# A change to a kernel

A Trainium2 kernel in raw Bass. Each change is traced through the code before it is run; then its result is given, and at the end why.

## The inputs

From the reference program:

~~~python
D_MODEL = 1024
BATCH = 1
SEQ = 256
DEPTH = 2
N_META = 16
CONV_GROUPS = 8
CONV_GROUP_DIM = 64
D_CONV = CONV_GROUPS * CONV_GROUP_DIM
CONV_WIDTH = 3
MLA_HEADS = 8
QK_NOPE = 64
QK_ROPE = 32
V_HEAD = 64
Q_LORA = 256
KV_LORA = 128
D_MLA = MLA_HEADS * V_HEAD
ROPE_BASE = 10000.0
Q_BLOCK = 128
NEG_INF = -1e30
D_FF = 2816
N_BRANCH = 2
ALPHA = (2 * DEPTH) ** 0.25
BETA = (8 * DEPTH) ** -0.25
LN_EPS = 1e-5
RMS_EPS = 1e-6
IN_SPLITS = (D_CONV, D_CONV, D_CONV, Q_LORA, KV_LORA, QK_ROPE, D_MODEL, D_MODEL)
D_IN = sum(IN_SPLITS)
CHUNK = 64
N_BRANCH_2 = 3
POOL_GROUPS = 4
POOL_GW = 128
POOL_W = POOL_GROUPS * POOL_GW
POOL_WINDOWS = (2, 4, 8, 16)
ML_HEADS = 4
ML_DH = 128
ML_W = ML_HEADS * ML_DH
CONV_W = 4
FOX_HEADS = 8
FOX_DH = 64
FOX_W = FOX_HEADS * FOX_DH
N_EXPERTS = 8
TOP_K = 2
D_FF_EXPERT = 3584
MOE_BLOCK = 128
NORM_EPS = 1e-6
IN_SIZES = (POOL_W, ML_W, ML_W, ML_W, ML_W, ML_HEADS, ML_HEADS, FOX_W, FOX_W, FOX_W, FOX_HEADS, N_BRANCH_2 * D_MODEL)
def setup_inputs(seed=0):
    out = dict(first_inputs(seed))
    for name, value in second_inputs(seed + 1).items():
        if name != "x":
            out[name + "_2"] = value
    return out
def setup_inputs(seed=0):
    import zlib
    import numpy as np
    out = dict(_drawn_inputs(seed))
    spreads = {}
    factors = {'mix_b_gate': 8.0,
     'q_norm_g': 8.0,
     'kv_norm_g': 6.786,
     'ml_b_i_2': 64.0,
     'moe_b_router_2': 3.671}
    for name, (base, spread) in spreads.items():
        noise = np.random.default_rng([zlib.crc32(name.encode()), seed]).standard_normal(out[name].shape)
        drawn = base * np.exp(spread * noise) if base else spread * noise
        out[name] = __import__('jax').numpy.asarray(drawn.astype(out[name].dtype))
    for name, factor in factors.items():
        out[name] = (out[name] * factor).astype(out[name].dtype)
    return out
~~~

## The kernel

This version passes the check below. Parts that the changes do not touch are left out, as marked.

~~~python
from contextlib import ExitStack
import numpy as np
import concourse.bass as bass
from concourse import mybir
F32 = mybir.dt.float32
F16 = mybir.dt.float16
U32 = mybir.dt.uint32
I32 = mybir.dt.int32
ALU = mybir.AluOpType
ACT = mybir.ActivationFunctionType
AX = mybir.AxisListType
P = 128
D = 1024
KC = D // P
SEQ = 256
META = 16
T1 = SEQ + META
T2 = SEQ
DEPTH = 2
# ... lines 20 to 37 left out
DOWN_COLS = 256
# ... lines 39 to 43 left out
        self.first, self.units, self.size, self.base, self.after, self.gates = first, units, size, base, after, gates
# ... lines 45 to 48 left out
    for name, units, size, who, outputs, up in rows:
# ... lines 50 to 78 left out
S1, L_UNITS, L_VEC, L_ACT, L_GATES = schedule(ROWS1, 0, 0, 0, 0, [UNIT, UNIT])
# ... lines 80 to 88 left out
C1 = {"ln_g": 0, "ln_b": 24, "gate_b": 48, "conv": 64, "q_g": 76, "kv_g": 78}
N1 = 79
C2 = {"mix_g": 0, "pool_s": 8, "conv": 12, "ml_g": 44, "ffn_g": 48}
# ... lines 92 to 97 left out
def over_units(eng, phase, quads, body, loop=True):
# ... lines 99 to 107 left out
def over_units_ahead(eng, phase, quads, split, take, loop=True):
# ... lines 109 to 130 left out
def allocate(nc, ctx):
    k = Core()
    def sb(name, shape, dt):
        return ctx.enter_context(nc.sbuf_tensor(name, shape, dt))
    def sem(name):
        return ctx.enter_context(nc.semaphore(name))
# ... lines 137 to 140 left out
    k.x_hi = sb("x_hi", [P, KC, T1], F16)
    k.x_lo = sb("x_lo", [P, KC, T1], F16)
    k.sq = sb("sq", [P, KC, T1], F32)
# ... lines 144 to 174 left out
    k.tmp = sb("tmp", [P, 3, T1], F32)
# ... lines 176 to 189 left out
    k.rstd = sb("rstd", [P, 2, T1], F32)
# ... lines 191 to 217 left out
    k.col = sb("col", [P, N1], F32)
    k.rows2 = sb("rows2", [N2, DEPTH, P], F32)
    k.col2 = sb("col2", [P, DEPTH, N2], F32)
# ... lines 221 to 225 left out
    k.mean_w = sb("mean_w", [P, P], F32)
    k.ones = sb("ones", [P, P], F32)
    k.cos = sb("cos", [P, T1], F32)
    k.sin = sb("sin", [P, T1], F32)
    k.rot = sb("rot", [P, ROPE], F32)
    k.place = sb("place", [ROPE, 2, QK], F32)
# ... lines 232 to 237 stand in the diff
    k.hi_ready = sem("hi_ready")
    k.parts_ready = sem("parts_ready")
    k.unit_done = sem("unit_done")
    k.vec_evac = sem("vec_evac")
    k.act_evac = sem("act_evac")
# ... lines 243 to 247 left out
    k.vec_turned = sem("vec_turned")
    k.vec_ready = sem("vec_ready")
    k.tokens_loaded = sem("tokens_loaded")
# ... lines 251 to 256 stand in the diff
    k.ln_centered = sem("ln_centered")
    k.ln_squared = sem("ln_squared")
    k.ln_var = sem("ln_var")
# ... lines 260 to 294 left out
    k.rms_squared = sem("rms_squared")
# ... lines 296 to 333 left out
def sp_program(sp, k, i, out):
    def slot(g, q, shape_a, src_a, shape_b=None, src_b=None):
        s = g % SLOTS
        sp.wait_ge(k.parts_ready, q * SLOTS + (g + 1))
        lo = 0
        for (c, n), src in ((shape_a, src_a), (shape_b, src_b)):
            dst = k.w32[:, s, lo:lo + c * n].rearrange("p (c n) -> p c n", n=n)
# ... lines 341 to 344 left out
    def up(phase, q, w_gate, w_up, gate0, up0):
        def unit(trip, j, g, q):
            u = (trip * SLOTS + j) * P
            slot(g, q, (KC, P), chunks(w_gate, 0, KC, u + gate0, P), (KC, P), chunks(w_up, 0, KC, u + up0, P))
        over_units(sp, phase, q, unit)
# ... lines 350 to 358 left out
    def wide(phase, q, w, col):
        def unit(trip, j, g, q):
            c = col(trip, j)
            slot(g, q, (KC // 2, 256), chunks(w, 0, KC // 2, c, 256), (KC // 2, 256), chunks(w, KC // 2, KC // 2, c, 256))
        over_units(sp, phase, q, unit)
    def part(phase, first, units):
        return Phase(phase.first + first, units, phase.size, 0, [], 0)
    with sp.Fori(0, DEPTH) as l:
# ... lines 367 to 370 left out
        win = S1["win"]
# ... lines 372 to 389 left out
    for l in range(DEPTH):
# ... lines 391 to 401 left out
        def branch2(trip, j, g, q):
            m = (trip * SLOTS + j) * P
            slot(g, q, (4, P), chunks(i["w_br_pool_2"][l], 0, 4, m, P), (4, P), chunks(i["w_br_ml_2"][l], 0, 4, m, P))
            dst = k.w32[:, g % SLOTS, 8 * P:12 * P].rearrange("p (c n) -> p c n", n=P)
            sp.dma_start(dst, chunks(i["w_br_fox_2"][l], 0, 4, m, P)).then_inc(k.fox_loaded[g % SLOTS], 16)
# ... lines 407 to 411 left out
    def moe_round(r):
        with sp.Fori(0, EXPERTS) as e:
# ... lines 414 to 417 left out
            def unit(trip, j, g, q):
                c, col = n * j, trip * DOWN_COLS
# ... lines 420 to 427 left out
def act_program(act, k, i, out):
    def split(g, q, size):
# ... lines 430 to 436 left out
        act.activation(k.w_hi[:, s, 0:size], k.w32[:, s, 0:size], ACT.Copy, scale=WS).then_inc(k.hi_ready, 1)
    def unit_used(g, q):
        act.wait_ge(k.unit_done, q * SLOTS + (g + 1 + SLOTS))
    def up(phase, q, vec0, gates0, t):
        def take(trip, j, g, q):
            o = trip * SLOTS + j
            unit_used(g, q)
            act.wait_ge(k.vec_evac, vec0 + o + (phase.base + 1))
            act.activation(k.silu[:, j % 2, 0:t], k.ps[:, 2 * (j % 2), 0:t], ACT.Silu, scale=UNW).then_inc(k.silu_ready, 1)
# ... lines 446 to 465 stand in the diff
        def copy(h):
            act.wait_ge(k.pt_written, items0 + nb * (h + 1))
            if h >= 2:
                act.wait_ge(k.heads_summed, heads0 + h - 1)
            if last_rows:
                act.activation(k.pt[:, h % 2, 0:416], k.ps[:, 6 + h % 2, 0:416], ACT.Copy)
                act.activation(k.pt[0:last_rows, h % 2, 416:432], k.ps[0:last_rows, 6 + h % 2, 416:432], ACT.Copy).then_inc(k.pt_ready, 1)
            else:
                act.activation(k.pt[:, h % 2, 0:384], k.ps[:, 6 + h % 2, 0:384], ACT.Copy).then_inc(k.pt_ready, 1)
# ... lines 475 to 489 left out
    for dst, src in ((k.ident, "c_ident"), (k.tri, "c_tri"), (k.ntri, "c_ntri"), (k.mask, "c_mask"), (k.rot, "c_rot")):
        act.dma_start(dst[:, :], i[src]).then_inc(k.const_loaded, 16)
        n_const += 1
    act.dma_start(k.tokens[0:META, 0, :], i["meta_tokens"]).then_inc(k.tokens_loaded, 16)
    act.dma_start(k.tokens[:, 1:3, :], i["x"][0].rearrange("(b p) d -> p b d", p=P)).then_inc(k.tokens_loaded, 16)
    for dst, src in ((k.cos[64:96, :], i["c_cos"]), (k.sin[64:96, :], i["c_sin"]), (k.place[:, :, :], i["c_place"]),
# ... lines 496 to 501 left out
        act.dma_start(dst, src).then_inc(k.const_loaded, 16)
        n_const += 1
    for name, c0, n in (("ml_b_i_2", 0, 4), ("ml_b_f_2", 4, 4), ("fox_b_f_2", 8, 8)):
        act.dma_start(k.gbias[:, :, c0:c0 + n], i[name].rearrange("(a l) n -> a l n", a=1).broadcast_to([P, DEPTH, n])).then_inc(k.const_loaded, 16)
        n_const += 1
    assert n_const == N_CONST
    for name, n in (("mix_g", 8), ("pool_s", 4), ("ml_g", 4), ("ffn_g", 8)):
        src = {"mix_g": "mix_norm_g_2", "pool_s": "pool_scale_2", "ml_g": "ml_norm_g_2", "ffn_g": "ffn_norm_g_2"}[name]
        act.dma_start(k.rows2[C2[name]:C2[name] + n, :, :], i[src].rearrange("l (c p) -> c l p", p=P)).then_inc(k.rows2_loaded, 16)
    for l in range(DEPTH):
        act.dma_start(k.rows2[C2["conv"]:C2["conv"] + 32, l, :], i["ml_conv_w_2"][l].rearrange("k (c p) -> (k c) p", p=P)).then_inc(k.rows2_loaded, 16)
    for c in range(KC):
# ... lines 514 to 520 stand in the diff
    cp.then_inc(k.cols2_ready, 1)
    split(0, 0, UNIT)
    split(1, 0, UNIT)
    with act.Fori(0, DEPTH) as l:
        q, vec0, act0, gates0 = l * (L_UNITS // SLOTS), l * L_VEC, l * L_ACT, l * L_GATES
        act.wait_ge(k.vec_turned, l + 1)
        for name, src, n in (("ln_g", i["ln_g"][l].rearrange("i (c p) -> (i c) p", p=P), 24),
                             ("ln_b", i["ln_b"][l].rearrange("i (c p) -> (i c) p", p=P), 24),
# ... lines 529 to 532 left out
            act.dma_start(k.rows[C1[name]:C1[name] + n, :], src).then_inc(k.vec_loaded, 16)
        up(S1["up1"], q, vec0, gates0 + S1["up1"].gates, T1)
        ahead_only(S1["down1"], q)
# ... lines 536 to 542 stand in the diff
            if u < 8:
                act.activation(k.mix1[:, 2 * u:2 * u + 2, :], k.ps[:, b:b + 2, 0:T1], ACT.Copy, scale=UNW).then_inc(k.act_evac, 1)
            else:
                for c in range(2):
                    n = 2 * (u - 8) + c
                    a = act.activation(k.mix1[:, 16 + n, :], k.ps[:, b + c, 0:T1], ACT.Sigmoid, scale=UNW,
                                       bias=k.col[:, C1["gate_b"] + n:C1["gate_b"] + n + 1])
                a.then_inc(k.act_evac, 1)
        win = S1["win"]
        for u in range(win.units):
# ... lines 553 to 556 left out
        act.activation(k.sq[:, 0:3, :], k.mix1[:, 12:15, :], ACT.Square).then_inc(k.lat_squared, 1)
        act.wait_ge(k.lat_mean, l + 1)
        act.activation(k.std[:, 0, :], k.ps[:, 4, 0:T1], ACT.Sqrt, bias=k.eps[:, 1:2], scale=float(D) / 256)
        act.activation(k.std[:, 1, :], k.ps[:, 5, 0:T1], ACT.Sqrt, bias=k.eps[:, 1:2], scale=float(D) / 128).then_inc(k.lat_std, 1)
        act.wait_ge(k.lat_normed, l + 1)
        act.activation(k.y_hi[:, 2, 0:3, :], k.sq[:, 3:6, :], ACT.Copy).then_inc(k.lat_hi, 1)
# ... lines 563 to 565 left out
        for u, (name, n_out) in enumerate((("uq", 2), ("uq", 2), ("uk", 4), ("uv", 3))):
            g = S1["uq"].first + u
            split(g + AHEAD, q, later[u])
            for o in range(n_out):
# ... lines 570 to 575 left out
                if name == "uq":
                    h = 4 * u + 2 * o
                    a = act.activation(k.qf[0:QK, h:h + 2, :], k.ps[0:QK, b:b + 2, 0:T1], ACT.Copy, scale=UNW)
                elif name == "uk":
                    a = act.activation(k.kf[0:NOPE, 2 * o:2 * o + 2, :], k.ps[0:NOPE, b:b + 2, 0:T1], ACT.Copy, scale=UNW)
                else:
                    n = QB1[o][1]
                    a = act.activation(k.vt1[0:n, o, :], k.ps[0:n, b, :], ACT.Copy, scale=UNW)
                a.then_inc(k.act_evac, 1)
        heads(l * 24, l * 8, QB1, HEADS1, softmax_exp, META)
        for c in range(4):
            act.wait_ge(k.heads_summed, l * 8 + 2 * c + 2)
# ... lines 588 to 601 stand in the diff
        def take_values(trip, j, g, q):
            unit_used(g, q)
            b = 2 * (j % 2)
            act.activation(k.vtok[:, :, 256 * j:256 * j + 256], k.ps[:, b:b + 2, 0:256], ACT.Copy, scale=UNW).then_inc(k.act_evac, 1)
        over_units_ahead(act, s["values"], 0, split, take_values)
        def take_small(trip, j, g, q):
            unit_used(g, q)
            act.activation(k.gp[:, :, :], k.ps[:, 0:2, 0:16], ACT.Copy, scale=UNW).then_inc(k.act_evac, 1)
        over_units_ahead(act, s["small"], 0, split, take_small)
        def take_plain(trip, j, g, q):
# ... lines 612 to 614 left out
            act.activation(k.mix2[:, bass.ds(c, 2), :], k.ps[:, b:b + 2, 0:T2], ACT.Copy, scale=UNW).then_inc(k.act_evac, 1)
# ... lines 616 to 621 left out
        act.activation(k.ge[:, :, :], k.gl[:, :, :], ACT.Ln, bias=1.0).then_inc(k.gate_ln, 1)
        def take_gated(trip, j, g, q):
# ... lines 624 to 626 left out
            act.activation(k.mix2[:, bass.ds(c, 2), :], k.ps[:, b:b + 2, 0:T2], ACT.Sigmoid, scale=UNW).then_inc(k.act_evac, 1)
# ... lines 628 to 633 left out
        for o in range(2):
# ... lines 635 to 637 left out
            a.then_inc(k.act_evac, 1)
# ... lines 639 to 642 left out
        act.activation(k.sq[:, 0:4, 0:T2], k.ps[:, 0:4, 0:T2], ACT.Square).then_inc(k.ml_squared, 1)
        act.wait_ge(k.ml_mean, l + 1)
        act.activation(k.sq[:, 4:8, 0:T2], k.ps[:, 4:6, :].rearrange("p b (h t) -> p (b h) t", t=T2), ACT.Sqrt, bias=k.eps[:, 1:2],
                       scale=float(D) / P).then_inc(k.ml_std, 1)
        act.wait_ge(k.ml_ready, l + 1)
        act.activation(k.y_hi[:, 1, :, 0:T2], k.sq[:, 0:4, 0:T2], ACT.Copy).then_inc(k.ml_hi, 1)
        heads(i0 + 8, h0 + ML_HEADS, QB2, FOX_HEADS, softmax_exp, 0)
        for c in range(4):
            act.wait_ge(k.heads_summed, h0 + ML_HEADS + 2 * c + 2)
            act.activation(k.y_hi[:, 2, c, 0:T2], k.ps[:, c, 0:T2], ACT.Copy).then_inc(k.y_hi_ready, 1)
        ahead_only(s["branch"], 0)
        ahead_only(s["wout"], 0)
        act.wait_ge(k.vec_evac, s["wout"].base + 4 + 2)
# ... lines 656 to 659 left out
    act.dma_start(k.final_g, i["final_norm_g_2"].rearrange("(a n) -> a n", a=1).broadcast_to([P, D])).then_inc(k.final_g_loaded, 16)
    act.wait_ge(k.xt_turned, 1)
    act.activation(k.xt_hi[:, :, :], k.ps[:, 0:4, :].rearrange("p (b c) n -> p b (c n)", b=2), ACT.Copy).then_inc(k.xt_hi_ready, 1)
    act.wait_ge(k.lg_ready, 1)
    act.activation(k.rt[:, :, 1], k.rt[:, :, 0], ACT.Exp).then_inc(k.lg_exped, 1)
    def take_gathered(n):
        act.wait_ge(k.hi_gathered, n + 1)
        act.activation(k.x_hi[:, :, 0:P], k.ps[:, 2:4, :].rearrange("p b (c s) -> p (b c) s", s=P), ACT.Copy).then_inc(k.xe_hi_ready, 1)
    def expert(r, e, sched, last):
# ... lines 669 to 673 left out
        def take_block(trip, j, g, q):
            if (trip, j) == HI_TAKEN and not last:
                take_gathered(n + 1)
            if j == DOWN_GROUPS - 1:
                unit_used(g, q)
                act.activation(k.d_hi, k.ps[:, trip % 2, 0:DOWN_COLS], ACT.Copy, scale=k.gate_now[:, 0:1]).then_inc(k.down_hi_ready, 1)
# ... lines 680 to 699 left out
    act.activation(k.ms[:, :, 1], k.ms[:, :, 0], ACT.Sqrt, bias=k.eps[:, 1:2], scale=1.0 / D).then_inc(k.final_std, 1)
# ... lines 701 to 704 left out
def vec_program(vec, k, i, out):
    def split(g, q, size):
        s = g % SLOTS
        vec.wait_ge(k.hi_ready, q * SLOTS + (g + 1))
        vec.scalar_tensor_tensor(k.w_lo[:, s, 0:size], k.w32[:, s, 0:size], WS, k.w_hi[:, s, 0:size],
                                 ALU.mult, ALU.subtract).then_inc(k.parts_ready, 1)
# ... lines 711 to 714 left out
    def up(phase, q, gates0, t, factor):
        def take(trip, j, g, q):
            o, b = trip * SLOTS + j, j % 2
            vec.wait_ge(k.silu_ready, gates0 + o + (phase.gates + 1))
            vec.wait_ge(k.ff_ready, gates0 + o + (phase.gates + 1))
            vec.scalar_tensor_tensor(k.prod[:, b, 0:t], k.silu[:, b, 0:t], factor * UNW, k.ps[:, 2 * b + 1, 0:t],
                                     ALU.mult, ALU.mult).then_inc(k.vec_evac, 1)
        over_units_ahead(vec, phase, q, split, take)
    def down(phase, q, add):
        def take(trip, j, g, q):
            if (j % 2) == 1:
                unit_used(g, q)
                add(trip * 2 + j // 2, k.ps[:, 2 * (j // 2), :])
        over_units_ahead(vec, phase, q, split, take)
# ... lines 729 to 763 stand in the diff
        for n in range(items + 1):
            if n < items:
                vec.wait_ge(k.scored, items0 + n + 1)
# ... lines 767 to 776 left out
    def softmax_norm(b, queries, keys):
        vec.reciprocal(k.stat[0:queries, b, 2:3], k.stat[0:queries, b, 1:2])
        vec.drain()
        vec.tensor_scalar(k.pr[0:queries, b, 0:keys], k.pr[0:queries, b, 0:keys], k.stat[0:queries, b, 2:3], None, ALU.mult).then_inc(k.probs_ready, 1)
    def mla_mask(h, j, b, first, queries, keys):
        vec.scalar_tensor_tensor(k.sc[0:queries, b, 0:keys], k.ps[0:queries, 4 + b, 0:keys], QK ** -0.5,
                                 k.mask[0:queries, 256 - first:256 - first + keys], ALU.mult, ALU.add)
        softmax_max(b, queries, keys)
    vec.memset(k.mean_w[:, :], 1.0 / D)
    vec.memset(k.ones[:, :], 1.0)
    vec.memset(k.eps[:, 0:1], LN_EPS * WS * WS)
    vec.memset(k.eps[:, 1:2], RMS_EPS).then_inc(k.consts_set, 1)
    vec.sem_inc(k.parts_ready, SLOTS)
    vec.sem_inc(k.unit_done, SLOTS)
    vec.sem_inc(k.vec_evac, 2)
    vec.sem_inc(k.vec_turned, 1)
# ... lines 793 to 800 stand in the diff
    split(1, 0, UNIT)
# ... lines 802 to 809 stand in the diff
        vec.wait_ge(k.lat_std, l + 1)
        vec.reciprocal(k.rstd[:, :, :], k.std[:, :, :])
        vec.drain()
        for c in range(3):
            a = vec.scalar_tensor_tensor(k.sq[:, 3 + c, :], k.mix1[:, 12 + c, :], k.col[:, C1["q_g"] + c:C1["q_g"] + c + 1],
                                         k.rstd[:, c // 2, :], ALU.mult, ALU.mult)
        a.then_inc(k.lat_normed, 1)
        vec.wait_ge(k.lat_hi, l + 1)
        vec.tensor_tensor(k.y_lo[:, 2, 0:3, :], k.sq[:, 3:6, :], k.y_hi[:, 2, 0:3, :], ALU.subtract).then_inc(k.lat_ready, 1)
# ... lines 819 to 823 left out
        vec.tensor_tensor(k.kf[r, :, :], k.tmp[r, 0:1, :].broadcast_to([ROPE, HEADS1, T1]),
                          k.tmp[r, 1:2, :].broadcast_to([ROPE, HEADS1, T1]), ALU.add).then_inc(k.k_full, 1)
# ... lines 826 to 828 left out
        vec.wait_ge(k.act_evac, l * L_ACT + (S1["uq"].base + 4 + 2))
        vec.tensor_tensor(k.rope_a[r, :, :], k.qf[r, :, :], k.cos[r, :].unsqueeze(1).broadcast_to([ROPE, HEADS1, T1]), ALU.mult)
        for n in range(2):
            vec.drain()
            vec.wait_ge(k.q_turned, l * 2 + n + 1)
            vec.tensor_tensor(k.sq[r, 0:4, :], k.ps[r, 4:8, 0:T1], k.sin[r, :].unsqueeze(1).broadcast_to([ROPE, 4, T1]), ALU.mult).then_inc(k.q_rot_used, 1)
# ... lines 835 to 842 left out
        def take_branch(trip, j, g, q):
# ... lines 844 to 846 left out
            vec.scalar_tensor_tensor(k.tmp[:, 1:2, :], k.ps[:, b + 1:b + 2, 0:T1], UNW, k.mix1[:, bass.ds(m + 24, 1), :],
                                     ALU.mult, ALU.mult).then_inc(k.vec_evac, 1)
            vec.drain()
            vec.tensor_tensor(k.tmp[:, 2:3, :], k.tmp[:, 0:1, :], k.tmp[:, 1:2, :], ALU.add)
            vec.drain()
            vec.tensor_copy(k.x_hi[:, bass.ds(m, 1), :], k.tmp[:, 2:3, :])
            vec.drain()
            vec.tensor_tensor(k.x_lo[:, bass.ds(m, 1), :], k.tmp[:, 2:3, :], k.x_hi[:, bass.ds(m, 1), :], ALU.subtract).then_inc(k.merged_ready, 1)
        over_units_ahead(vec, S1["branch"], q, split, take_branch)
        def take_wo(trip, j, g, q):
            c, b = (trip * SLOTS + j) * 2, 2 * (j % 2)
# ... lines 858 to 874 stand in the diff
        vec.tensor_tensor(k.gx[:, :, :], k.gp[:, :, :], k.gbias[:, l, :].unsqueeze(1).broadcast_to([P, 2, 16]), ALU.add).then_inc(k.small_ready, 1)
        ahead_only(s["plain"], 0)
        vec.wait_ge(k.gate_ln, l + 1)
        vec.scalar_tensor_tensor(k.lf[:, :, :], k.gx[:, :, 4:16], 0.0, k.ge[:, :, 4:16], ALU.min, ALU.subtract).then_inc(k.lf_ready, 1)
# ... lines 879 to 886 left out
        def ml_mask(h, j, b, first, queries, keys):
# ... lines 888 to 891 left out
            vec.tensor_scalar(k.stat[:, b, 1:2], k.stat[:, b, 0:1], k.cum[:, j, h:h + 1], -1.0, ALU.max, ALU.mult).then_inc(k.masked, 1)
        def ml_norm(b, queries, keys):
# ... lines 894 to 902 left out
            vec.tensor_scalar(pr, pr, k.stat[:, b, 6:7], None, ALU.mult).then_inc(k.probs_ready, 1)
# ... lines 904 to 917 left out
        vec.tensor_tensor(k.sq[:, 0:4, 0:T2], k.sq[:, 0:4, 0:T2], k.mix2[:, 20:24, :], ALU.mult).then_inc(k.ml_ready, 1)
        vec.wait_ge(k.ml_hi, l + 1)
        vec.tensor_tensor(k.y_lo[:, 1, :, 0:T2], k.sq[:, 0:4, 0:T2], k.y_hi[:, 1, :, 0:T2], ALU.subtract).then_inc(k.ml_parts, 1)
        heads(i0 + 2 * ML_HEADS, QB2, FOX_HEADS, fox_mask, softmax_norm)
        vec.wait_ge(k.act_evac, s["group"].base + 2 + 2)
# ... lines 923 to 925 left out
        for c in range(4):
            vec.wait_ge(k.y_hi_ready, (DEPTH + l) * 4 + c + 1)
            a = vec.tensor_tensor(k.y_lo[:, 2, c, 0:T2], k.ps[:, c, 0:T2], k.y_hi[:, 2, c, 0:T2], ALU.subtract)
        a.then_inc(k.y_ready, 1)
        def take_branch2(trip, j, g, q):
# ... lines 931 to 935 left out
            a.then_inc(k.vec_evac, 1)
# ... lines 937 to 941 left out
            vec.tensor_copy(k.x_hi[:, bass.ds(m, 1), 0:T2], k.prod[:, 1:2, 0:T2])
            vec.drain()
            vec.tensor_tensor(k.x_lo[:, bass.ds(m, 1), 0:T2], k.prod[:, 1:2, 0:T2], k.x_hi[:, bass.ds(m, 1), 0:T2], ALU.subtract).then_inc(k.merged_ready, 1)
        over_units_ahead(vec, s["branch"], 0, split, take_branch2)
        def take_wout(trip, j, g, q):
            c, b = (trip * SLOTS + j) * 2, 2 * (j % 2)
            unit_used(g, q)
            x = k.h[:, bass.ds(c, 2), META:T1]
# ... lines 950 to 956 stand in the diff
    vec.memset(k.zeros, 0.0).then_inc(k.zeros_set, 1)
    vec.wait_ge(k.routed, 1)
    vec.tensor_tensor(k.lg[:, :, :], k.ps[:, 4, 0:2 * EXPERTS].rearrange("p (b e) -> p b e", e=EXPERTS),
                      k.rb[:, :].unsqueeze(1).broadcast_to([P, 2, EXPERTS]), ALU.add)
# ... lines 961 to 966 left out
    vec.tensor_tensor(k.rt[:, :, 0], k.top[:, :, 1], k.top[:, :, 0], ALU.subtract).then_inc(k.lg_ready, 1)
# ... lines 968 to 971 left out
        for n, dst in enumerate((k.ga, k.gb)):
            vec.tensor_scalar(dst[:, b, :], k.eidx[:, :], k.topf[:, b, n:n + 1], None, ALU.is_equal)
    vec.drain()
    vec.tensor_tensor(k.member[:, :, :], k.ga[:, :, :], k.gb[:, :, :], ALU.add).then_inc(k.member_ready, 1)
# ... lines 976 to 988 left out
    vec.tensor_tensor(k.sel[:, :, :], k.member[:, :, :], k.ps[:, 5, 0:2 * EXPERTS].rearrange("p (b e) -> p b e", e=EXPERTS), ALU.mult).then_inc(k.sel_ready, 1)
    vec.wait_ge(k.xt_hi_ready, 1)
    vec.tensor_tensor(k.xt_lo[:, :, :], k.ps[:, 0:4, :].rearrange("p (b c) n -> p b (c n)", b=2), k.xt_hi[:, :, :], ALU.subtract).then_inc(k.xt_ready, 1)
    def dispatch(r):
# ... lines 993 to 998 left out
        vec.tensor_scalar(k.to_token[:, :, :], spread, -float(P * r), k.slot_col[:, 0:1], ALU.add, ALU.is_equal).then_inc(k.choice_ready, 1)
# ... lines 1000 to 1007 left out
    def take_gathered(n):
        vec.wait_ge(k.lo_gathered, n + 1)
        vec.tensor_copy(k.x_lo[:, :, 0:P], k.ps[:, 2:4, :].rearrange("p b (c s) -> p (b c) s", s=P)).then_inc(k.xe_ready, 1)
# ... lines 1011 to 1042 left out
def pool_program(pool, k, i, out):
    def up(phase, vec0, t, a_hi, a_lo):
        def take(trip, j, g, q):
            o, b = trip * SLOTS + j, j % 2
            pool.wait_ge(k.vec_evac, vec0 + o + (phase.base + 2 + 1))
            pool.sem_inc(k.pool_steps, 1)
            pool.tensor_copy(a_hi[:, bass.ds(o, 1), :], k.prod[:, b:b + 1, 0:t])
            pool.drain()
            pool.tensor_tensor(a_lo[:, bass.ds(o, 1), :], k.prod[:, b:b + 1, 0:t], a_hi[:, bass.ds(o, 1), :], ALU.subtract).then_inc(k.ff_ready, 1)
        over_units(pool, phase, 0, take)
# ... lines 1053 to 1055 left out
    with pool.Fori(0, DEPTH) as l:
# ... lines 1057 to 1073 left out
        pool.tensor_tensor(k.y_lo[:, 0, :, :], c_acc, k.y_hi[:, 0, :, :], ALU.subtract).then_inc(k.conv_ready, 1)
        up(S1["up2"], l * L_VEC, T1, k.a_hi1, k.a_lo1)
    for l in range(DEPTH):
        s = S20 if l == 0 else S21
        pool.wait_ge(k.act_evac, s["plain"].base + 10 + 2)
# ... lines 1079 to 1120 left out
    def moe_round(r):
        with pool.Fori(0, EXPERTS) as e:
            up(SE["up"], (e + r * EXPERTS) * EC, P, k.a_hi3, k.a_lo3)
# ... lines 1124 to 1127 left out
        moe_round(1)
def pe_program(pe, k, i, out):
    def parts(acc, w_hi, w_lo, x_hi, x_lo, first, last):
# ... lines 1131 to 1138 stand in the diff
    def stand_alone():
        pe.sem_inc(k.pe_steps, 1)
    def weights(g, q):
        pe.wait_ge(k.parts_ready, q * SLOTS + (g + 1 + SLOTS))
# ... lines 1143 to 1155 stand in the diff
        half = fc // 2
        def unit(trip, j, g, q):
            second = j % 2
            weights(g, q)
            pe.wait_ge(k.ff_ready, gates + (2 + (1 + second) * half))
            if not second:
                pe.wait_ge(k.vec_evac, vec0 + (trip * 2 + j // 2) + (phase.base + 1))
# ... lines 1163 to 1189 stand in the diff
        nb = len(qb)
        items = heads * nb
        def turn(n):
# ... lines 1193 to 1226 left out
    for c in range(KC):
        if c >= 4:
            pe.wait_ge(k.turned_out, c - 3)
        for b, (at, n) in enumerate(((0, META), (META, P), (META + P, P))):
# ... lines 1231 to 1234 left out
    for l in range(DEPTH):
        a = pe.transpose(k.ps[:, 6, l * N2:(l + 1) * N2], k.rows2[:, l, :], k.ident[0:N2, 0:N2])
    a.then_inc(k.cols2_turned, 1)
# ... lines 1238 to 1253 stand in the diff
        pe.matmul(k.ps[:, 5, 0:T1], k.mean_w[:, :], k.sq[:, 2, :], start=True, stop=True).then_inc(k.lat_mean, 1)
        for n in range(2):
            a = pe.matmul(k.ps[0:QK, 6 + n, 0:T1], k.place[:, n, :], k.mix1[0:ROPE, 15, :], start=True, stop=True)
        a.then_inc(k.kr_placed, 1)
        pe.wait_ge(k.lat_ready, l + 1)
        x_hi, x_lo = k.y_hi[:, 2], k.y_lo[:, 2]
        o = 0
        def acc_free(o):
            pe.wait_ge(k.act_evac, act0 + (S1["uq"].base + o + 1))
# ... lines 1263 to 1283 left out
        for b, (first, n, _) in enumerate(QB1):
            acc_free(o)
            acc, t = k.ps[0:n, 2 * (o % 2), :], slice(first, first + n)
# ... lines 1287 to 1291 left out
        pe.wait_ge(k.act_evac, act0 + (S1["uq"].base + 4 + 2))
# ... lines 1293 to 1310 left out
        stand_alone()
        def branch(trip, j, g, q):
            s, b = g % SLOTS, 2 * (j % 2)
            weights(g, q)
            pe.wait_ge(k.vec_evac, vec0 + (trip * SLOTS + j) + (S1["branch"].base + 1))
            for n in range(2):
                a = chain(k.ps[:, b + n, 0:T1], s, [(n * 512 + c * P, P, c) for c in range(4)], k.y_hi[:, n], k.y_lo[:, n])
            a.then_inc(k.unit_done, 1)
        over_units(pe, S1["branch"], q, branch)
# ... lines 1320 to 1336 stand in the diff
            weights(g, q)
# ... lines 1338 to 1343 stand in the diff
            tok = slice(t * P, (t + 1) * P)
            pe.matmul(acc, k.x_hi[:, kc, tok], k.w_hi[:, st, c:c + n], start=first, stop=False)
            pe.matmul(acc, k.x_lo[:, kc, tok], k.w_hi[:, st, c:c + n], start=False, stop=False)
            return pe.matmul(acc, k.x_hi[:, kc, tok], k.w_lo[:, st, c:c + n], start=False, stop=last)
# ... lines 1348 to 1350 left out
        pe.wait_ge(k.act_evac, s["small"].base + 2)
# ... lines 1352 to 1356 left out
        pe.wait_ge(k.act_evac, s["plain"].base + 2)
# ... lines 1358 to 1373 left out
        def spread(r, b, keys, log_i):
            for c in range(keys // P):
                col = lambda x, n: x[:, c, n:n + 1].broadcast_to([P, P])
                a = pe.matmul(k.ps[:, 4 + b, 256 + c * P:256 + keys], col(k.lf, r), k.ntri[:, 0:keys - c * P], start=c == 0,
                              stop=not log_i and c == keys // P - 1)
            if log_i:
                for c in range(keys // P):
                    col = lambda x, n: x[:, c, n:n + 1].broadcast_to([P, P])
# ... lines 1382 to 1401 left out
        pe.wait_ge(k.y_ready, DEPTH + l + 1)
        pe.wait_ge(k.ml_parts, l + 1)
        def branch2(trip, j, g, q):
            st, b = g % SLOTS, 2 * (j % 2)
            weights(g, q)
            pe.wait_ge(k.vec_evac, (trip * SLOTS + j) + (s["branch"].base + 1))
            for n in range(3):
                a = chain(k.ps[:, b + n // 2, 256 * (n % 2):256 * (n % 2) + 256], st, [(n * 512 + c * P, P, c) for c in range(4)],
                          k.y_hi[:, n, :, 0:T2], k.y_lo[:, n, :, 0:T2])
            a.then_inc(k.unit_done, 1)
        over_units(pe, s["branch"], 0, branch2)
        pe.wait_ge(k.merged_ready, (DEPTH + l) * KC + KC)
# ... lines 1414 to 1423 stand in the diff
    a.then_inc(k.routed, 1)
    for t in range(2):
        for c in range(KC):
            a = pe.transpose(k.ps[:, 2 * t + c // 4, (c % 4) * P:(c % 4 + 1) * P], k.sq[:, c, t * P:(t + 1) * P], k.ident[:, :])
# ... lines 1428 to 1454 left out
    def expert(r, e, sched, last):
# ... lines 1456 to 1461 left out
        def unit(trip, j, g, q):
            s = g % SLOTS
            weights(g, q)
            if trip == 0:
                pe.wait_ge(k.ff_ready, n * EC + (sched["up"].gates + 2 + (j + 1) * chunks))
            if trip < 2 and j == 0:
                pe.wait_ge(k.vec_evac, n * EC + (sched["down"].base + 1))
            acc = k.ps[:, trip % 2, 0:DOWN_COLS]
# ... lines 1470 to 1567 left out
~~~

## The check

Each version is built for the chip and then run in the instruction-level simulator with its race detector on. The run must end, and the outputs must be finite and agree with the reference within bounds. A version can fail by a data race, a semaphore race, a deadlock, NaN or inf, wrong values, a read of memory that it has not written, or a refusal by the build. The simulator fills memory that was never written with NaN and refuses most reads of bytes that still belong to an earlier tile.

## Change 1, to the kernel above

~~~diff
--- before.py
+++ after.py
@@ -232,6 +232,7 @@
     k.icnt = sb("icnt", [P, 4, 16], F32)
     k.eidx = sb("eidx", [P, EXPERTS], F32)
     k.eps = sb("eps", [P, 3], F32)
+    k.warm = sb("warm", [P, 1], F32)
     k.ps = ctx.enter_context(nc.psum_tensor("ps", [P, 8, 512], F32))
     k.loaded = [sem(f"loaded{j}") for j in range(SLOTS)]
     k.fox_loaded = [sem(f"fox_loaded{j}") for j in range(SLOTS)]
@@ -251,6 +252,9 @@
     k.turned = sem("turned")
     k.turned_out = sem("turned_out")
     k.h_ready = sem("h_ready")
+    k.sum_added = sem("sum_added")
+    k.ln_scaled = sem("ln_scaled")
+    k.rms_scaled = sem("rms_scaled")
     k.x_hi_ready = sem("x_hi_ready")
     k.x_ready = sem("x_ready")
     k.ln_mean = sem("ln_mean")
@@ -446,20 +450,31 @@
         over_units_ahead(act, phase, q, split, take)
     def ahead_only(phase, q):
         over_units_ahead(act, phase, q, split, lambda trip, j, g, q: None)
-    def layer_norm(n):
-        act.wait_ge(k.ln_centered, n + 1)
-        act.activation(k.sq[:, :, :], k.h[:, :, :], ACT.Square).then_inc(k.ln_squared, 1)
+    def root_ready():
+        act.activation(k.warm[:, :], k.eps[:, 0:1], ACT.Sqrt)
+    def layer_norm(n, b0):
+        root_ready()
+        for c in range(KC):
+            act.wait_ge(k.ln_centered, n * KC + (c + 1))
+            act.activation(k.sq[:, c, :], k.h[:, c, :], ACT.Square).then_inc(k.ln_squared, 1)
         act.wait_ge(k.ln_var, n + 1)
         act.activation(k.std[:, 0, :], k.ps[:, 5, 0:T1], ACT.Sqrt, bias=k.eps[:, 0:1]).then_inc(k.ln_std, 1)
-        act.wait_ge(k.h_ready, n + 1)
-        act.activation(k.x_hi[:, :, :], k.h[:, :, :], ACT.Copy).then_inc(k.x_hi_ready, 1)
+        for c in range(KC):
+            act.wait_ge(k.ln_scaled, n * KC + (c + 1))
+            act.activation(k.x_hi[:, c, :], k.sq[:, c, :], ACT.Identity, bias=k.col[:, b0 + c:b0 + c + 1]).then_inc(k.x_hi_ready, 1)
+        for c in range(KC):
+            a = act.activation(k.h[:, c, :], k.sq[:, c, :], ACT.Identity, bias=k.col[:, b0 + c:b0 + c + 1])
+        a.then_inc(k.h_ready, 1)
     def rms_norm(n, to_parts=True):
-        act.activation(k.sq[:, :, 0:T2], k.h[:, :, META:T1], ACT.Square).then_inc(k.rms_squared, 1)
+        root_ready()
+        for c in range(KC):
+            act.activation(k.sq[:, c, 0:T2], k.h[:, c, META:T1], ACT.Square).then_inc(k.rms_squared, 1)
         act.wait_ge(k.rms_mean, n + 1)
         act.activation(k.std[:, 0, 0:T2], k.ps[:, 4, 0:T2], ACT.Sqrt, bias=k.eps[:, 1:2]).then_inc(k.rms_std, 1)
         if to_parts:
-            act.wait_ge(k.h_ready, 3 * DEPTH + n + 1)
-            act.activation(k.x_hi[:, :, 0:T2], k.sq[:, :, 0:T2], ACT.Copy).then_inc(k.x_hi_ready, 1)
+            for c in range(KC):
+                act.wait_ge(k.rms_scaled, n * KC + c + 1)
+                act.activation(k.x_hi[:, c, 0:T2], k.sq[:, c, 0:T2], ACT.Copy).then_inc(k.x_hi_ready, 1)
     def heads(items0, heads0, blocks, heads, exp, last_rows):
         nb = len(blocks)
         items = heads * nb
@@ -514,7 +529,8 @@
         act.wait_ge(k.turned, c + 1)
         act.activation(k.h[:, c, :], k.ps[:, 4 + c % 4, 0:T1], ACT.Copy).then_inc(k.turned_out, 1)
     act.drain()
-    act.activation(k.x_hi[:, :, :], k.h[:, :, :], ACT.Copy).then_inc(k.x_hi_ready, 1)
+    act.activation(k.x_hi[:, :, :], k.h[:, :, :], ACT.Copy).then_inc(k.x_hi_ready, KC)
+    act.sem_inc(k.h_ready, 1)
     act.wait_ge(k.cols2_turned, 1)
     for l in range(DEPTH):
         cp = act.activation(k.col2[:, l, :], k.ps[:, 6, l * N2:(l + 1) * N2], ACT.Copy)
@@ -536,7 +552,7 @@
         act.wait_ge(k.vec_turned, l + 2)
         act.activation(k.col[:, :], k.ps[:, 6, 0:N1], ACT.Copy).then_inc(k.vec_ready, 1)
         act.drain()
-        layer_norm(l * 3)
+        layer_norm(l * 3, C1["ln_b"])
         def take_win(u, g, q):
             unit_used(g, q)
             b = 2 * (u % 2)
@@ -588,14 +604,15 @@
             act.activation(k.y_hi[:, 1, c, :], k.ps[:, c, 0:T1], ACT.Copy).then_inc(k.y_hi_ready, 1)
         ahead_only(S1["branch"], q)
         ahead_only(S1["wo"], q)
-        layer_norm(l * 3 + 1)
+        layer_norm(l * 3 + 1, C1["ln_b"] + KC)
         up(S1["up2"], q, vec0, gates0 + S1["up2"].gates, T1)
         ahead_only(S1["down2"], q)
-        layer_norm(l * 3 + 2)
+        layer_norm(l * 3 + 2, C1["ln_b"] + 2 * KC)
     for l in range(DEPTH):
         s = S20 if l == 0 else S21
         if l == 0:
-            act.wait_ge(k.h_ready, 3 * DEPTH)
+            act.drain()
+            act.wait_ge(k.x_ready, (3 * DEPTH + 1) * KC)
         else:
             act.wait_ge(k.vec_evac, V_LAYER1 + 2)
         rms_norm(2 * l)
@@ -729,35 +746,50 @@
     def add_scaled(m, acc):
         vec.scalar_tensor_tensor(k.h[:, bass.ds(m, 1), :], k.h[:, bass.ds(m, 1), :], WS * ALPHA, acc[:, 0:T1].unsqueeze(1),
                                  ALU.mult, ALU.add).then_inc(k.vec_evac, 1)
+        vec.drain()
+        add_sum(m)
+    def start_sum(n):
+        vec.drain()
+        vec.wait_ge(k.h_ready, n + 1)
+        vec.memset(k.tmp[:, 2:3, :], 0.0)
+        vec.drain()
+    def add_sum(m):
+        vec.tensor_tensor(k.tmp[:, 2:3, :], k.tmp[:, 2:3, :], k.h[:, bass.ds(m, 1), :], ALU.add).then_inc(k.sum_added, 1)
+        vec.drain()
     def add_plain(m, acc):
         x = k.h[:, bass.ds(m, 1), META:T1]
         vec.scalar_tensor_tensor(x, acc[:, 0:T2].unsqueeze(1), UNW, x, ALU.mult, ALU.add).then_inc(k.vec_evac, 1)
-    def per_chunk(x, t, n):
-        return x[:, 0:t].unsqueeze(1).broadcast_to([P, n, t])
+    def scaled(c, t, lo, x_hi0):
+        if c < KC:
+            t(c)
+        if lo and c > 0:
+            vec.wait_ge(k.x_hi_ready, x_hi0 + c)
+            lo(c - 1).then_inc(k.x_ready, 1)
     def layer_norm(n, g0, b0):
         vec.wait_ge(k.ln_mean, n + 1)
-        vec.tensor_tensor(k.h[:, :, :], k.h[:, :, :], per_chunk(k.ps[:, 4, :], T1, KC), ALU.subtract).then_inc(k.ln_centered, 1)
+        for c in range(KC):
+            vec.tensor_tensor(k.h[:, c, :], k.h[:, c, :], k.ps[:, 4, 0:T1], ALU.subtract).then_inc(k.ln_centered, 1)
         vec.wait_ge(k.ln_std, n + 1)
         vec.reciprocal(k.rstd[:, 0, :], k.std[:, 0, :])
         vec.drain()
-        vec.tensor_tensor(k.h[:, :, :], k.h[:, :, :], per_chunk(k.rstd[:, 0, :], T1, KC), ALU.mult)
-        vec.drain()
-        for c in range(KC):
-            a = vec.tensor_scalar(k.h[:, c, :], k.h[:, c, :], k.col[:, g0 + c:g0 + c + 1], k.col[:, b0 + c:b0 + c + 1], ALU.mult, ALU.add)
-        a.then_inc(k.h_ready, 1)
-        vec.wait_ge(k.x_hi_ready, n + 2)
-        vec.tensor_tensor(k.x_lo[:, :, :], k.h[:, :, :], k.x_hi[:, :, :], ALU.subtract).then_inc(k.x_ready, 1)
-    def rms_norm(n, l, g0, dst, to_parts=True):
+        def t(c):
+            vec.scalar_tensor_tensor(k.sq[:, c, :], k.h[:, c, :], k.col[:, g0 + c:g0 + c + 1], k.rstd[:, 0, :],
+                                     ALU.mult, ALU.mult).then_inc(k.ln_scaled, 1)
+        def lo(c):
+            return vec.scalar_tensor_tensor(k.x_lo[:, c, :], k.sq[:, c, :], k.col[:, b0 + c:b0 + c + 1], k.x_hi[:, c, :], ALU.add, ALU.subtract)
+        for c in range(KC + 1):
+            scaled(c, t, lo, (n + 1) * KC)
+    def rms_norm(n, l, g0, to_parts=True):
         vec.wait_ge(k.rms_std, n + 1)
         vec.reciprocal(k.rstd[:, 0, 0:T2], k.std[:, 0, 0:T2])
         vec.drain()
-        for c in range(KC):
-            a = vec.scalar_tensor_tensor(dst[:, c, 0:T2], k.h[:, c, META:T1], k.col2[:, l, g0 + c:g0 + c + 1], k.rstd[:, 0, 0:T2],
-                                         ALU.mult, ALU.mult)
-        a.then_inc(k.h_ready, 1)
-        if to_parts:
-            vec.wait_ge(k.x_hi_ready, 3 * DEPTH + n + 2)
-            vec.tensor_tensor(k.x_lo[:, :, 0:T2], dst[:, :, 0:T2], k.x_hi[:, :, 0:T2], ALU.subtract).then_inc(k.x_ready, 1)
+        def t(c):
+            vec.scalar_tensor_tensor(k.sq[:, c, 0:T2], k.h[:, c, META:T1], k.col2[:, l, g0 + c:g0 + c + 1], k.rstd[:, 0, 0:T2],
+                                     ALU.mult, ALU.mult).then_inc(k.rms_scaled, 1)
+        def lo(c):
+            return vec.tensor_tensor(k.x_lo[:, c, 0:T2], k.sq[:, c, 0:T2], k.x_hi[:, c, 0:T2], ALU.subtract)
+        for c in range(KC + 1):
+            scaled(c, t, lo if to_parts else None, (3 * DEPTH + n + 1) * KC)
     def heads(items0, blocks, heads, mask, norm):
         nb = len(blocks)
         items = heads * nb
@@ -793,8 +825,8 @@
     vec.sem_inc(k.act_evac, 2)
     vec.sem_inc(k.ff_ready, 2)
     vec.wait_ge(k.const_loaded, 16 * N_CONST)
-    vec.wait_ge(k.x_hi_ready, 1)
-    vec.tensor_tensor(k.x_lo[:, :, :], k.h[:, :, :], k.x_hi[:, :, :], ALU.subtract).then_inc(k.x_ready, 1)
+    vec.wait_ge(k.x_hi_ready, KC)
+    vec.tensor_tensor(k.x_lo[:, :, :], k.h[:, :, :], k.x_hi[:, :, :], ALU.subtract).then_inc(k.x_ready, KC)
     vec.wait_ge(k.cols2_ready, 1)
     vec.tensor_scalar(k.pscale[:, :, :], k.col2[:, :, C2["pool_s"]:C2["pool_s"] + 4], UNW, None, ALU.mult).then_inc(k.consts_set, 1)
     split(0, 0, UNIT)
@@ -802,8 +834,8 @@
     with vec.Fori(0, DEPTH) as l:
         q, gates0 = l * (L_UNITS // SLOTS), l * L_GATES
         up(S1["up1"], q, gates0, T1, 0.5)
+        start_sum(l * 3)
         down(S1["down1"], q, add_scaled)
-        vec.drain()
         vec.wait_ge(k.vec_ready, l + 1)
         layer_norm(l * 3, C1["ln_g"], C1["ln_b"])
         ahead_only(S1["win"], q)
@@ -858,17 +890,22 @@
             unit_used(g, q)
             h = k.h[:, bass.ds(c, 2), :]
             vec.scalar_tensor_tensor(h, h, WS * ALPHA, k.ps[:, b:b + 2, 0:T1], ALU.mult, ALU.add).then_inc(k.vec_evac, 1)
+            vec.drain()
+            for n in range(2):
+                add_sum(c + n)
+        start_sum(l * 3 + 1)
         over_units_ahead(vec, S1["wo"], q, split, take_wo)
-        vec.drain()
         layer_norm(l * 3 + 1, C1["ln_g"] + KC, C1["ln_b"] + KC)
         up(S1["up2"], q, gates0, T1, 0.5)
+        start_sum(l * 3 + 2)
         down(S1["down2"], q, add_scaled)
-        vec.drain()
         layer_norm(l * 3 + 2, C1["ln_g"] + 2 * KC, C1["ln_b"] + 2 * KC)
     for l in range(DEPTH):
         s = S20 if l == 0 else S21
         vec.drain()
-        rms_norm(2 * l, l, C2["mix_g"], k.sq)
+        if l == 0:
+            vec.wait_ge(k.h_ready, 3 * DEPTH + 1)
+        rms_norm(2 * l, l, C2["mix_g"])
         ahead_only(s["values"], 0)
         ahead_only(s["small"], 0)
         vec.wait_ge(k.act_evac, s["small"].base + 1 + 2)
@@ -950,7 +987,7 @@
             vec.scalar_tensor_tensor(x, k.ps[:, b:b + 2, 0:T2], UNW, x, ALU.mult, ALU.add).then_inc(k.vec_evac, 1)
         over_units_ahead(vec, s["wout"], 0, split, take_wout)
         vec.drain()
-        rms_norm(2 * l + 1, l, C2["ffn_g"], k.sq, to_parts=l == 0)
+        rms_norm(2 * l + 1, l, C2["ffn_g"], to_parts=l == 0)
         if l == 0:
             up(s["up"], 0, 0, T2, 1.0)
             down(s["down"], 0, add_plain)
@@ -1131,8 +1168,10 @@
         pe.matmul(acc, w_hi, x_hi, start=first, stop=False)
         pe.matmul(acc, w_hi, x_lo, start=False, stop=False)
         return pe.matmul(acc, w_lo, x_hi, start=False, stop=last)
-    def chain(acc, s, tiles, x_hi, x_lo, first=True, last=True):
+    def chain(acc, s, tiles, x_hi, x_lo, first=True, last=True, ready=None):
         for n, (c, m, kc) in enumerate(tiles):
+            if ready is not None:
+                pe.wait_ge(k.x_ready, ready + (kc + 1))
             a = parts(acc, k.w_hi[:, s, c:c + m], k.w_lo[:, s, c:c + m], x_hi[:, kc, :], x_lo[:, kc, :],
                       first and n == 0, last and n == len(tiles) - 1)
         return a
@@ -1143,13 +1182,14 @@
     def all_out(vec, act):
         pe.wait_ge(k.vec_evac, vec)
         pe.wait_ge(k.act_evac, act)
-    def up(phase, q, vec0, x_hi, x_lo, t):
+    def up(phase, q, vec0, x_hi, x_lo, t, ready=None):
         def unit(trip, j, g, q):
             s, b = g % SLOTS, 2 * (j % 2)
             weights(g, q)
             pe.wait_ge(k.vec_evac, vec0 + (trip * SLOTS + j) + (phase.base + 1))
             for n in range(2):
-                a = chain(k.ps[:, b + n, 0:t], s, [(n * D + kc * P, P, kc) for kc in range(KC)], x_hi, x_lo)
+                a = chain(k.ps[:, b + n, 0:t], s, [(n * D + kc * P, P, kc) for kc in range(KC)], x_hi, x_lo,
+                          ready=ready if n == 0 and j == 0 else None)
             a.then_inc(k.unit_done, 1)
         over_units(pe, phase, q, unit)
     def down(phase, q, vec0, gates, a_hi, a_lo, t, fc):
@@ -1163,27 +1203,26 @@
             chain(k.ps[:, 2 * (j // 2), 0:t], g % SLOTS, [(c * P, P, second * half + c) for c in range(half)], a_hi, a_lo,
                   first=not second, last=bool(second)).then_inc(k.unit_done, 1)
         over_units(pe, phase, q, unit)
-    def wide(phase, q, evac, evac0, x_hi, x_lo, t):
+    def wide(phase, q, evac, evac0, x_hi, x_lo, t, ready=None):
         def unit(trip, j, g, q):
             s, b = g % SLOTS, 2 * (j % 2)
             weights(g, q)
             pe.wait_ge(evac, evac0 + (trip * SLOTS + j) + (phase.base + 1))
             for n in range(2):
-                a = chain(k.ps[:, b + n, 0:t], s, [(kc * 256 + n * P, P, kc) for kc in range(KC)], x_hi, x_lo)
+                a = chain(k.ps[:, b + n, 0:t], s, [(kc * 256 + n * P, P, kc) for kc in range(KC)], x_hi, x_lo,
+                          ready=ready if n == 0 and j == 0 else None)
             a.then_inc(k.unit_done, 1)
         over_units(pe, phase, q, unit)
-    def layer_norm(n, vec):
-        pe.wait_ge(k.vec_evac, vec)
+    def layer_norm(n):
+        pe.wait_ge(k.sum_added, n * KC + KC)
+        pe.matmul(k.ps[:, 4, 0:T1], k.mean_w[:, :], k.tmp[:, 2, :], start=True, stop=True).then_inc(k.ln_mean, 1)
         for c in range(KC):
-            a = pe.matmul(k.ps[:, 4, 0:T1], k.mean_w[:, :], k.h[:, c, :], start=c == 0, stop=c == KC - 1)
-        a.then_inc(k.ln_mean, 1)
-        pe.wait_ge(k.ln_squared, n + 1)
-        for c in range(KC):
+            pe.wait_ge(k.ln_squared, n * KC + (c + 1))
             a = pe.matmul(k.ps[:, 5, 0:T1], k.mean_w[:, :], k.sq[:, c, :], start=c == 0, stop=c == KC - 1)
         a.then_inc(k.ln_var, 1)
     def rms_norm(n):
-        pe.wait_ge(k.rms_squared, n + 1)
         for c in range(KC):
+            pe.wait_ge(k.rms_squared, n * KC + c + 1)
             a = pe.matmul(k.ps[:, 4, 0:T2], k.mean_w[:, :], k.sq[:, c, 0:T2], start=c == 0, stop=c == KC - 1)
         a.then_inc(k.rms_mean, 1)
     def heads(items0, heads0, qb, kb, heads, score, value, acc, free):
@@ -1238,16 +1277,12 @@
     pe.wait_ge(k.cols2_ready, 1)
     with pe.Fori(0, DEPTH) as l:
         q, vec0, act0, gates0 = l * (L_UNITS // SLOTS), l * L_VEC, l * L_ACT, l * L_GATES
-        pe.wait_ge(k.x_ready, l * 3 + 1)
-        stand_alone()
-        up(S1["up1"], q, vec0, k.x_hi, k.x_lo, T1)
+        up(S1["up1"], q, vec0, k.x_hi, k.x_lo, T1, l * (3 * KC))
         down(S1["down1"], q, vec0, gates0, k.a_hi1, k.a_lo1, T1, FC)
         pe.wait_ge(k.vec_loaded, l * 96 + 96)
         pe.transpose(k.ps[:, 6, 0:N1], k.rows[:, :], k.ident[0:N1, 0:N1]).then_inc(k.vec_turned, 1)
-        layer_norm(l * 3, vec0 + (S1["down1"].base + KC + 2))
-        pe.wait_ge(k.x_ready, l * 3 + 2)
-        stand_alone()
-        wide(S1["win"], q, k.act_evac, act0, k.x_hi, k.x_lo, T1)
+        layer_norm(l * 3)
+        wide(S1["win"], q, k.act_evac, act0, k.x_hi, k.x_lo, T1, l * (3 * KC) + KC)
         pe.wait_ge(k.lat_squared, l + 1)
         pe.matmul(k.ps[:, 4, 0:T1], k.mean_w[:, :], k.sq[:, 0, :], start=True, stop=False)
         pe.matmul(k.ps[:, 4, 0:T1], k.mean_w[:, :], k.sq[:, 1, :], start=False, stop=True)
@@ -1320,17 +1355,14 @@
         pe.wait_ge(k.merged_ready, l * KC + KC)
         stand_alone()
         wide(S1["wo"], q, k.vec_evac, vec0, k.x_hi, k.x_lo, T1)
-        layer_norm(l * 3 + 1, vec0 + (S1["wo"].base + 4 + 2))
-        pe.wait_ge(k.x_ready, l * 3 + 3)
-        stand_alone()
-        up(S1["up2"], q, vec0, k.x_hi, k.x_lo, T1)
+        layer_norm(l * 3 + 1)
+        up(S1["up2"], q, vec0, k.x_hi, k.x_lo, T1, l * (3 * KC) + 2 * KC)
         down(S1["down2"], q, vec0, gates0 + FC, k.a_hi1, k.a_lo1, T1, FC)
-        layer_norm(l * 3 + 2, vec0 + (S1["down2"].base + KC + 2))
+        layer_norm(l * 3 + 2)
     x_hi, x_lo = k.x_hi[:, :, 0:T2], k.x_lo[:, :, 0:T2]
     for l in range(DEPTH):
         s = S20 if l == 0 else S21
         rms_norm(2 * l)
-        pe.wait_ge(k.x_ready, 3 * DEPTH + 2 * l + 2)
         all_out((DEPTH * L_VEC if l == 0 else V_LAYER1) + 2, s["values"].base + 2)
         def values(trip, j, g, q):
             st, b = g % SLOTS, 2 * (j % 2)
@@ -1338,6 +1370,8 @@
             pe.wait_ge(k.act_evac, s["values"].base + j + 1)
             for t in range(2):
                 for kc in range(KC):
+                    if j == 0 and t == 0:
+                        pe.wait_ge(k.x_ready, (3 * DEPTH + 2 * l + 1) * KC + kc + 1)
                     a = parts_turned(k.ps[:, b + t, 0:256], st, kc * 256, 256, kc, t, kc == 0, kc == KC - 1)
             a.then_inc(k.unit_done, 1)
         def parts_turned(acc, st, c, n, kc, t, first, last):
@@ -1414,10 +1448,9 @@
         wide(s["wout"], 0, k.vec_evac, 0, x_hi, x_lo, T2)
         rms_norm(2 * l + 1)
         if l == 0:
-            pe.wait_ge(k.x_ready, 3 * DEPTH + 2 * l + 3)
-            up(s["up"], 0, 0, x_hi, x_lo, T2)
+            up(s["up"], 0, 0, x_hi, x_lo, T2, (3 * DEPTH + 2 * l + 2) * KC)
             down(s["down"], 0, 0, s["up"].gates, k.a_hi2, k.a_lo2, T2, FC)
-    pe.wait_ge(k.h_ready, 3 * DEPTH + 2 * DEPTH)
+    pe.wait_ge(k.rms_scaled, 2 * DEPTH * KC)
     for t in range(2):
         for c in range(KC):
             a = pe.matmul(k.ps[:, 4, t * EXPERTS:(t + 1) * EXPERTS], k.sq[:, c, t * P:(t + 1) * P], k.wr[:, c, :], start=c == 0, stop=c == KC - 1)
~~~

### Trace

1. The hunks, in order.
 - Allocation: `k.warm` [P,1] F32, semaphores `sum_added`, `ln_scaled`, `rms_scaled`.
 - ACT norms: a dummy Sqrt into `warm`; per-chunk Square; `x_hi` from `sq` by Identity plus bias; then `h` from `sq`.
 - ACT prologue: `x_hi_ready` +KC, `h_ready` +1. New `b0` arguments. The first second-stack layer gets a drain and an `x_ready` wait.
 - Vector: running sum in `tmp[:, 2]`; per-chunk centering, scaling and low parts. Prologue `x_ready` +KC. `start_sum` at three places. An `h_ready` wait at the second stack.
 - PE: per-chunk `x_ready` waits in `chain`, `up`, `wide`, `values`; mean from `tmp[:, 2]` into bank 4; variance into bank 5; the router waits on `rms_scaled`.

2. `x_hi_ready`, KC = 8. The prologue gives 8. Norm n adds 8. Vector waits `x_hi0 + c` before `lo(c - 1)`, with `(n + 1) * KC`. For n=0, c=1 it waits for 9, met by ACT chunk 0; c=8 waits for 16, chunk 7. For n=5, c=8 it waits for 56. RMS n=0 has base (6+0+1)*8 = 56, which is 8 plus 48. n=1 has base 64, n=2 has 72. n=3 has `to_parts` false in vector and skips `lo`. The counts agree.

3. `x_ready`. The prologue gives 8. `up1` at l=0 waits 1..8. `win` at l=0 has base 8, waits 9..16, norm 0. `up2` has base 16, norm 1. `up1` at l=1 has base 24, waits 25..32, norm 2: 8+16+8 = 32. `values` at l=0 waits 57..64, after 8+48 = 56. `up` of the second stack has base 64. `values` at l=1 has base 72. All match the producing chunk.

4. Does a later half or unit read a chunk nobody waited for? The wait is kept only for `n == 0 and j == 0`. That chain runs kc 0..7, so at its end all eight waits were met before n=1 or j=1 issues on PE. In `values` the t=0 pass does the same. Closed by PE program order.

5. `h_ready`. ACT issues `act.sem_inc(k.h_ready, 1)` after the `h` copies and `act.drain()`, so the value 1 means `h` is written. The `x_hi` copy still reading `h` is covered by vector's `x_hi_ready >= KC`. `start_sum(n)` waits n+1: n=0 wants 1, n=1 wants 2 (norm 0's last `h` write), n=3 wants 4. The six norms end at 7, and the second stack waits `3 * DEPTH + 1` = 7. No cycle: ACT's `h` loop needs only `ln_scaled`, which vector posts before reaching the next `start_sum`.

6. `sum_added`. `down` calls `add` for m = trip*2 + j//2, eight times; each posts one. `take_wo` handles two chunks in each of four units, eight again. `add_plain` posts none. PE waits n*8+8. Is the partial sum read stale by vector? The Trainium skill on VectorE says a same-engine read-after-write is not made safe by the pipeline flush alone. Here `vec.drain()` stands between the `h` write and `add_sum`, inside `add_sum` after each add, and after the memset. That closes it.

7. Mean value: `mean_w` is 1/D, and the product with the chunk sum gives the sum over partitions divided by D, the former mean. The memset starts each norm at 0. Between `start_sum` and the matmul, the printed vector code in `down` and `wo` touches `h` and the weight parts, and `tmp` only in `add_sum`. `take_branch` writes `tmp[:, 2:3]`, but ends before `start_sum(l * 3 + 1)`, which drains first. The next vector write of `tmp` is after `ln_mean`, so PE has read it.

8. The removed PE wait on `vec_evac` before bank 4: `sum_added` is posted by later vector instructions than the evacuations. Those evacuations use banks 0 to 3; the norm uses 4 and 5. Vector reads bank 4 for centering while PE writes bank 5 and ACT reads bank 5 only after `ln_var`. Banks differ, so no collision.

9. Centering: eight in-place writes of `h[:, c]`, each posting `ln_centered`; ACT waits n*8+c+1 for its Square, and PE waits `ln_squared` at the same count. Vector `t(c)` then rereads `h` after `ln_std` and a drain. It overwrites `sq[:, c]` only after `ln_std`, behind `ln_var`, behind all PE reads of `sq`.

10. Does `lo(c - 1)` read `sq[:, c - 1]` stale on vector, with no drain after `t(c - 1)`? The wait on `x_hi_ready` is met by ACT's chunk c-1, which itself waited `ln_scaled` (or `rms_scaled`) from `t(c - 1)`. The chain passes through completion semaphores, so the write has landed. The RMS form closes identically.

11. ACT writes `h[:, c]` at the end. The vector read in `t(c)` finished, as `ln_scaled` was waited. PE no longer reads `h` in the norm. Vector's next `h` write, in `add_scaled` or `take_wo`, follows `start_sum`'s wait. Simultaneous reads of `sq` by ACT and by vector's `lo` are harmless.

12. Who rewrites `sq` next? After norm 0, ACT's `Square` into `sq[:, 0:3]` needs `win` results, which needed all `x_ready`, so vector's `lo` reads are done. Vector's writes of `sq[:, 3 + c]` follow `lat_std` from ACT, later than the `h` loop. At the second stack ACT drains and waits `x_ready >= 56`, covering both `lo` reads and its own `h` writes before the RMS Square. For n=2 the `V_LAYER1` wait is later than vector's `lo` of n=1.

13. `x_hi` and `x_lo` overwrites: in norm n ACT waits `ln_scaled`, behind `ln_var`, behind PE's preceding matmuls that read them. RMS 0: vector's last read of `x_hi` is covered by 56. RMS 1: `rms_scaled` follows `rms_mean`, after `wout`.

14. Values: `x_hi` = rounded(sq + b), `x_lo` = (sq + b) − `x_hi`, `h` = sq + b, with sq = centered·g·rstd. ACT's bias columns 24, 32 and 40 match vector's `b0`. ACT wrote `col` itself and drained. It is rewritten only after the next layer's `vec_turned`, behind `up1`, which needed norm 2's `x_ready`.

15. `root_ready` reads `eps[:, 0:1]` earlier than before. By the first norm ACT has passed `unit_done` waits for `up1`, which needed `x_ready` from a vector instruction after the memsets. The Sqrt of a positive constant is finite; nobody reads `warm`. Space grows by a few bytes.

16. Legality: centering and scaling use at most one PSUM input; Identity takes a [P,1] bias. `then_inc(..., KC)` puts 8 on a compute instruction, while the Trainium skill's overview states compute semaphores by 1. The printed `sem_inc(k.parts_ready, SLOTS)` is a separate increment instruction, so this stays a small doubt about the build. The dropped `stand_alone()` leaves a loop opening directly inside PE's layer loop; vector's layer loop already opens with `up`.

17. Router: PE waits `rms_scaled >= 2 * DEPTH * KC` = 32, four norms of eight, so all `sq` chunks are there. Left-out users of `h_ready` or `per_chunk` cannot be judged.

18. Weighing: no fault was followed to a failure. The riskiest new access is vector's `lo` rereading `sq` with no drain, closed by `vec.wait_ge(k.x_hi_ready, x_hi0 + c)`. Next is ACT's late write of `h`, closed by `vec.wait_ge(k.h_ready, n + 1)`. The forecast is a pass, with a residue for the increment by 8 and the unseen lines.

Verdict before the run: it passes the check (chance of passing: 85 in 100).

### Result

The version passed the check.

## Why change 1 passed

A near version failed with a data race:

~~~text
RaceCondition: Single-core race (core 0)
WRITE(sq) without proper synchronization with prior op READ(sq) which is DVE instruction #861, but this WRITE is only synchronized with DVE instructions through #860.
[cut]
~~~

From that version to this one:

~~~diff
--- before.py
+++ after.py
@@ -613,4 +613,5 @@
         if l == 0:
             act.drain()
+            act.wait_ge(k.x_ready, (3 * DEPTH + 1) * KC)
         else:
             act.wait_ge(k.vec_evac, V_LAYER1 + 2)
~~~

The place that could most easily have broken is the hand-over of `k.sq` from the last `layer_norm` to the first `rms_norm`. After norm 5, vector still reads `k.sq[:, c, :]` in `lo`, while ACT goes on to Square the same chunks. `lo` runs one chunk behind `t`, so the last vector instructions are `t(7)`, `lo(6)`, `lo(7)`. ACT's last wait on vector inside the norm is `ln_scaled` for chunk 7, posted by `t(7)`. It proves `lo(0)` to `lo(5)` done, but not the last two.

`act.wait_ge(k.x_ready, (3 * DEPTH + 1) * KC)` asks for 56: 8 from the prologue and 48 from six norms, so `lo(7)` has completed. No cycle arises, because ACT posted the `x_hi_ready` that `lo(7)` needs before this wait.

The near version had only `act.drain()`, which orders ACT's own `h` writes and says nothing about vector. Its message fits: a write of `sq` was synchronized through DVE #860 but not with the read #861. Likely #860 is `t(7)` and #861 is `lo(6)`; the message does not name them.

The deciding rule comes from the code and the message: a write needs a wait, directly or through another engine, on the increment posted by the other engine's last read, or on a later one that covers it. The architecture page says engines synchronize only through semaphores. The near version on a chip: not run.

The trace in hindsight. Step 12 decided it: it names the ACT drain and the wait for `x_ready >= 56` before the RMS Square, and step 3 supplies the `x_ready` count (8 + 48 = 56); the 56 in step 2 is that of `x_hi_ready`. Step 18 ranks the `lo` reread of `sq` and the late `h` write highest, though the near run shows the step 12 hand-over is the fragile one.

The pass settles, for the build and simulator, the step 16 doubts: `then_inc(..., KC)` on a compute instruction and the dropped `stand_alone()`. Step 12 used the `V_LAYER1` wait, whose value is left out. Step 17 left unseen users of `h_ready` open.

To carry over. When a whole-tensor step is split into chunks with one engine's read running a chunk behind its write, check that the next engine to overwrite the buffer waits, directly or through another engine, on the increment of the last lagging read or a later one that covers it, not on that of the last write.
